# A change to a kernel

A Trainium2 kernel in raw Bass. Each change is traced through the code before it is run; then its result is given, and at the end why.

## The inputs

From the reference program:

~~~python
D_MODEL = 4096
BATCH = 1
SEQ = 256
DEPTH = 1
HEAD_DIM = 128
Q_BLOCK = 128
SUPER_LEN = 1024
ROPE_THETA = 10000.0
NORM_EPS = 1e-6
SB_HEADS = 4
DSA_HEADS = 4
DSA_KV_HEADS = 1
DSA_IDX_HEADS = 4
DSA_IDX_DIM = 64
DSA_TOPK = 256
NSA_HEADS = 4
NSA_KV_HEADS = 1
NSA_CMP_LEN = 32
NSA_CMP_STRIDE = 16
NSA_SLC_LEN = 32
NSA_N_SEL = 8
NSA_WINDOW = 512
NSA_FORCED_SCORE = 1e4
DIL_PATTERNS = ((128, 1), (512, 4), (2048, 16))
DIL_GROUPS = len(DIL_PATTERNS)
DIL_HEADS_PER_GROUP = 2
DIL_MAX_WINDOW = max(w for w, _ in DIL_PATTERNS)
N_BRANCHES = 4
GATE_RANK = 256
PEER_HEADS = 8
PEER_N_KEYS = 64
PEER_EXPERTS = PEER_N_KEYS ** 2
PEER_KEY_DIM = 128
PEER_TOPK = 16
SB_W = SB_HEADS * HEAD_DIM
DSA_Q_W = DSA_HEADS * HEAD_DIM
DSA_KV_W = DSA_KV_HEADS * HEAD_DIM
DSA_IQ_W = DSA_IDX_HEADS * DSA_IDX_DIM
NSA_Q_W = NSA_HEADS * HEAD_DIM
NSA_KV_W = NSA_KV_HEADS * HEAD_DIM
DIL_Q_W = DIL_GROUPS * DIL_HEADS_PER_GROUP * HEAD_DIM
DIL_KV_W = DIL_HEADS_PER_GROUP * HEAD_DIM
def setup_inputs(seed: int = 0) -> dict:
    key = jax.random.key(seed)
    ks = jax.random.split(key, 16)
    def nrm(k, shape, scale):
        return jax.random.normal(k, shape, jnp.float32) * scale
    return {
        'x': nrm(ks[0], (BATCH, SEQ, D_MODEL), 1.0),
        'norm_mix': 1.0 + nrm(ks[1], (DEPTH, D_MODEL), 0.02),
        'w_in': nrm(ks[2], (DEPTH, D_MODEL, IN_WIDTH), D_MODEL ** -0.5),
        'qk_gain': 1.0 + nrm(ks[3], (DEPTH, N_QK_GAINS, HEAD_DIM), 0.02),
        'nsa_pe': nrm(ks[4], (DEPTH, 2, NSA_CMP_LEN, HEAD_DIM), 0.1),
        'nsa_w1': nrm(ks[5], (DEPTH, 2, NSA_CMP_LEN, HEAD_DIM, HEAD_DIM), (NSA_CMP_LEN * HEAD_DIM) ** -0.5),
        'nsa_w2': nrm(ks[6], (DEPTH, 2, HEAD_DIM, HEAD_DIM), HEAD_DIM ** -0.5),
        'gate_down': nrm(ks[7], (DEPTH, D_MODEL, GATE_RANK), D_MODEL ** -0.5),
        'gate_up': nrm(ks[8], (DEPTH, N_BRANCHES, GATE_RANK, D_MODEL), GATE_RANK ** -0.5),
        'w_branch': nrm(ks[9], (DEPTH, BRANCH_WIDTH, D_MODEL), SB_W ** -0.5),
        'w_out': nrm(ks[10], (DEPTH, D_MODEL, D_MODEL), D_MODEL ** -0.5),
        'norm_ffn': 1.0 + nrm(ks[11], (DEPTH, D_MODEL), 0.02),
        'peer_wq': nrm(ks[12], (DEPTH, D_MODEL, PEER_HEADS * PEER_KEY_DIM), D_MODEL ** -0.5),
        'peer_subkeys': nrm(ks[13], (DEPTH, PEER_HEADS, 2, PEER_N_KEYS, PEER_KEY_DIM // 2), (PEER_KEY_DIM // 2) ** -0.5),
        'peer_u': nrm(ks[14], (DEPTH, PEER_EXPERTS, D_MODEL), D_MODEL ** -0.5),
        'peer_v': nrm(ks[15], (DEPTH, PEER_EXPERTS, D_MODEL), (PEER_HEADS * PEER_TOPK) ** -0.5),
    }
def setup_inputs(seed=0):
    import zlib
    import numpy as np
    out = dict(_drawn_inputs(seed))
    spreads = {}
    factors = {'norm_mix': 3.2, 'qk_gain': 8.0, 'nsa_pe': 3.708, 'norm_ffn': 23.199}
    for name, (base, spread) in spreads.items():
        noise = np.random.default_rng([zlib.crc32(name.encode()), seed]).standard_normal(out[name].shape)
        drawn = base * np.exp(spread * noise) if base else spread * noise
        out[name] = __import__('jax').numpy.asarray(drawn.astype(out[name].dtype))
    for name, factor in factors.items():
        out[name] = (out[name] * factor).astype(out[name].dtype)
    return out
~~~

## The kernel

This version passes the check below. Parts that the changes do not touch are left out, as marked.

~~~python
import numpy as np
import concourse.bass as bass
from concourse import mybir
F32 = mybir.dt.float32
F32R = mybir.dt.float32r
BF16 = mybir.dt.bfloat16
U32 = mybir.dt.uint32
ALU = mybir.AluOpType
ACT = mybir.ActivationFunctionType
AX = mybir.AxisListType.X
P = 128
S = 256
NT = S // P
D = 4096
KT = D // P
HD = 128
EPS = 1e-6
SCALE = HD ** -0.5
NEG = -1e38
TAKEN = -3e38
TINY = float(np.finfo(np.float32).tiny)
B_Q, B_K, B_KC, B_IQ, B_IK, B_IW, B_CG, B_VC, B_V = 0, 512, 640, 768, 1024, 1088, 1092, 1104, 1232
C_Q, C_VS, C_VW = 1360, 2128, 2256
D_Q, D_V = 2384, 3408
Z_COL = 3664
A_Q, A_V = 3920, 4944
NCOL = 5456
NG1 = 11
W1C = NCOL // NG1
assert NG1 * W1C == NCOL and W1C <= 512
SKEW = 512 - W1C
FIRST = NCOL - (NG1 - 1) * 512
def in_cols(g):
    return slice(max(FIRST + 512 * (g - 1), 0), FIRST + 512 * g)
def in_width(g):
    return 512 if g else FIRST
HEADS = {
    "b": (B_Q, 6, 5, ((0, 4, 0), (4, 5, 1))),
    "c": (C_Q, 6, 6, ((0, 4, 2), (4, 5, 4), (5, 6, 5))),
    "d": (D_Q, 8, 8, ((0, 6, 6), (6, 8, 7))),
}
OUT_COL = {"b": B_Q, "c": C_Q, "d": D_Q, "a": A_Q}
RING = 4
LEAD = RING - 1
CPG = KT // 2
GRP = D // 512
MERGE = ("b", "c", "d", "a")
MIX_K = {"b": 4, "c": 4, "d": 2, "a": 4}
CH_MIX = NG1 * CPG
MIX_CH, _c = {}, CH_MIX
for _b in MERGE:
    MIX_CH[_b] = _c
    _c += GRP * (1 + MIX_K[_b] // 2)
CH_OUT = _c
CH_WQ = CH_OUT + GRP * CPG
CH_U = CH_WQ + 2 * CPG
CH_V = CH_U + GRP * CPG
CH_END = CH_V + GRP * CPG
GN_MIX = NG1
GN_OUT = GN_MIX + 2 * 4 * GRP
GN_WQ = GN_OUT + GRP
GN_U = GN_WQ + 2
GN_V = GN_U + GRP
CH_F = CH_V + 2 * CPG
PAIRS = GRP // 2
FAST = (0, 2, 4, 6, 8, 10)
NF = len(FAST)
NCMP = (S - 32) // 16 + 1
PH, PK = 8, 16
KB = 1024
NX2 = 24
HOT = 8
ROUNDS = S // HOT
B_READY, C_READY, D_READY, A_READY = 51, 83, 131, 179
NORM_AT = {"b": 52, "c": 91, "d": 132}
NORM_STEP = {"b": 1, "c": 2, "d": 2}
TURNS = [(52, 0, "i", (0,)), (53, 1, "i", (1,)), (54, 2, "i", (2,)),
         (61, 2, "b", (5, 6)), (62, 3, "b", (0, 1)), (64, 2, "b", (2, 3)), (65, 3, "b", (4,)),
         (104, 3, "c", (0, 1)), (106, 2, "c", (2, 3)), (107, 3, "c", (4, 5)),
         (144, 2, "d", (0, 1)), (146, 2, "d", (2, 3)), (148, 2, "d", (4, 5)), (150, 2, "d", (6, 7)),
         (182, 0, "a", (0, 1)), (183, 1, "a", (2, 3)), (184, 2, "a", (4, 5)), (185, 3, "a", (6, 7))]
Z_TURN = 152
INDEX_AT = (57, 64)
INDEX_READ = (61, 70)
CMP_PART = (0, 1, 2, 3, 4, 5, 6, 7, 14, 15, 12, 13, 8, 9, 10, 11)
CMP_LOAD = {30: "a", 32: "b", 34: "c", 46: "d"}
CMP_SPLIT = [33 + 2 * k if k < 8 else 72 + 2 * (k - 8) for k in range(16)]
CMP_B = 66
CMP_HID = (69, 70, 83, 91)
CMP_OUT = 95
PASSES = [("b", 0, 0), ("b", 1, 0),
          ("c", 0, 1), ("c", 0, 2), ("c", 0, 0), ("c", 1, 1), ("c", 1, 2), ("c", 1, 0),
          ("d", 0, 0), ("d", 1, 0)]
PASS_AT = (75, 82, 110, 117, 124, 131, 138, 145, 157, 165)
STICK_Z, STICK_SUM, STICK_V = (189, 205), (201, 218), (213, 225)
STICK_ABS, STICK_EXP, STICK_LN, STICK_EXPS, STICK_HI = (192, 208), (195, 210), (198, 213), (210, 222), (216, 228)
STICK_MASK, STICK_ARG, STICK_W_AT, STICK_LO = (200, 215), (204, 221), (212, 224), (218, 229)
CONST_AT = 22
WARM = 13
ROWS_AT, SQUARES_X, FIRST_OUT = (18, 20, 23, 25), (22, 24, 27, 29), 31
SQUARES_H = (CH_WQ + 5, CH_WQ + 8, CH_WQ + 10, CH_WQ + 13)
ROW_WIDTHS = ((0, 1, 16), (1, 2, 8), (3, 4, 4), (7, 8, 2), (15, 1, 1))
NPAIR = sum(n * w for _, n, w in ROW_WIDTHS)
UNITS = 4
STEPS = 5 * UNITS + 1
TURN_Q, COPY_Q, SCORE_K, COPY_K = 2, 6, 6, 10
RANK_AT = CH_WQ + CPG + COPY_K + 1
SOFTMAX_AT = RANK_AT + (NT * PH // UNITS) * STEPS
PICKS_TURN = SOFTMAX_AT + 1
SCATTER_AT = PICKS_TURN + LEAD + 2
ROUND_AT = {SCATTER_AT + n + n // 11: n for n in range(ROUNDS)}
PUT_END = max(ROUND_AT) + LEAD + 1
WEIGH_AT = {max(PUT_END + 2 + q, CH_V + CPG // 2 + 3 + q - 14 if q >= 14 else 0): q for q in range(CPG)}
WMAT_LO_AT = {max(PUT_END + 4 + q, CH_V + q - 1) if q >= 4 else PUT_END + 4 + q: q for q in range(CPG)}
assert len(WEIGH_AT) == len(WMAT_LO_AT) == CPG and PUT_END + 4 < CH_V
def key_count(br, h, part):
    return NCMP if (br, part) == ("c", 0) else (h + 1) * P
STICK_W = S + S - P
def raw_parts(m4):
    one, two = CPG // RING, CH_MIX // RING
    return m4 + 1 + (min(max(m4 + 1 - one, 0), two - one) if isinstance(m4, int) else two - one)
def chunk_width(s):
    return in_width(s // CPG) if s < CH_MIX else 512
def fast_count(m, kp):
    return (m - 1) * NF + FAST.index(kp)
def first_part(br, part):
    return br != "c" or part == 1
def last_part(br, part):
    return br != "c" or part == 0
def build(nc, io):
    base = (nc.sbuf_base + 31) // 32 * 32
    XT0 = base
    RG0 = XT0 + 64 * KB
    MG0 = RG0 + 12 * RING * KB
    CN0 = MG0 + 32 * KB
    def at(name, shape, dt, off):
        return nc.alloc_sbuf_tensor_at(name, shape, dt, offset=off)
    cursor = [CN0]
    def const(name, shape, dt=F32):
        t = at(name, shape, dt, cursor[0])
        cursor[0] += (int(np.prod(shape[1:])) * 4 + 31) // 32 * 32
        assert cursor[0] <= nc.sbuf_usable_end, name
        return t
    xt_hi = at("xt_hi", [P, KT, S], F32R, XT0)
    xt_lo = at("xt_lo", [P, KT, S], F32R, XT0 + 32 * KB)
    w_raw = at("w_raw", [P, RING, 1024], F32, RG0)
    w_hi = at("w_hi", [P, RING, 1024], F32R, RG0 + 4 * RING * KB)
    w_lo = at("w_lo", [P, RING, 1024], F32R, RG0 + 8 * RING * KB)
    xt_raw = at("xt_raw", [P, KT, S], F32, MG0)
    rows = at("rows", [P, NT, D], F32, MG0)
    feat = {"c": at("feat_c", [P, 6, S], F32, MG0), "b": at("feat_b", [P, 7, S], F32, MG0 + 8 * KB),
            "d": at("feat_d", [P, 8, S], F32, MG0 + 8 * KB), "a": at("feat_a", [P, 8, S], F32, XT0),
            "i": at("idx_t", [P, 3, S], F32, MG0 + 16 * KB)}
    probs_of = [at(f"probs{h}", [P, 6, (h + 1) * P], F32, MG0 + 16 * KB) for h in range(NT)]
    probs_t = at("probs_t", [P, 2, 4, P], F32, MG0 + 22 * KB)
    sel_mask = at("sel_mask", [P, NT, S], F32, MG0 + 26 * KB)
    idx_tmp = at("idx_tmp", [P, S], F32, MG0 + 28 * KB)
    idx_sum = at("idx_sum", [P, S], F32, MG0 + 29 * KB)
    rope_tmp = at("rope_tmp", [P, 8 * HD], F32, MG0 + 28 * KB)
    ident = const("ident", [P, P])
    g_mix = const("g_mix", [P, KT])
    g_ffn = const("g_ffn", [P, KT])
    small = const("small", [P, 320])
    PJ0 = cursor[0]
    proj = const("proj", [P, NT, NCOL])
    row = NCOL * 4
    def over(name, shape, col):
        first = PJ0 + col * 4 // 512 * 512
        second = PJ0 + (row + col * 4 + (0 if col else 511)) // 512 * 512
        return at(name + "_hi", shape, F32R, first), at(name + "_lo", shape, F32R, second)
    warm = at("warm", [P, 5 * P], BF16, PJ0)
    ot = {b: over("ot_" + b, [P, NT, MIX_K[b], P], OUT_COL[b]) for b in MERGE}
    zt = over("zt", [P, NT, 2, P], D_Q + 512)
    tail0 = cursor[0]
    mix_rows = at("mix_rows", [P, 4, 4, NT, 32], F32, PJ0 + row)
    mix_blk = [at(f"mix_blk{i}", [P, 4, 256], F32, PJ0 + 4 * i * KB) for i in range(2)]
    mix_t = [at(f"mix_t{i}", [P, 4, 2, 2, NT, 32], F32, (PJ0 + row + 4 * KB, tail0 + 8 * KB)[i]) for i in range(2)]
    mix_d = [nc.dram_tensor(f"mix_blocks{i}", (4, 32, 4, 256), F32, kind="Internal").ap() for i in range(2)]
    causal = const("causal", [P, NT, S])
    cmp_bp = at("cmp_bp", [P, 2, 32, 3, NCMP], BF16, cursor[0])
    cmp_zero = at("cmp_zero", [P, P], BF16, cursor[0] + 2 * 32 * 3 * NCMP * 2)
    dil = const("dil", [P, NT, 3, S])
    gate = at("gate", [P, 2, NT, 512], F32, tail0)
    rope = const("rope", [P, 3, NT, 64])
    gains = const("gains", [P, 8, HD])
    cmp_mask = const("cmp_mask", [P, NT, NCMP])
    pe_t = const("pe_t", [P, 2, 32])
    cmp_w2 = const("cmp_w2", [P, 2, P])
    cmp_b = const("cmp_b", [P, 2, 32, NCMP])
    cmp_h = const("cmp_h", [P, 2, NCMP])
    def cmp_at(i):
        if i >= 14:
            return PJ0 + (i - 14) * row + in_cols(4).start * 4
        return MG0 + 2 * KB * (i - (8 if 8 <= i < 12 else 1 if i >= 12 else 0))
    cmp_in = {i: at(f"cmp_in{i}", [P, 4 * n, P], F32, cmp_at(i))
              for i, n in ((0, 4), (4, 4), (12, 2), (14, 1), (15, 1), (8, 4))}
    cmp_raw = [cmp_in[f][:, 4 * (i - f):4 * (i - f) + 4, :] for i in range(16)
               for f in (max(f for f in cmp_in if f <= i),)]
    cmp_pc = [at(f"cmp_pc{i}", [P, 3, 4, P], BF16, PJ0 + i // 4 * row + in_cols(5).start * 4 + i % 4 * 3 * KB)
              for i in range(8)]
    k_cmp = at("k_cmp", [NCMP, HD], F32, MG0 + 6 * KB)
    v_cmp = at("v_cmp", [NCMP, HD], F32, MG0 + 6 * KB + 512)
    k_sq = at("k_sq", [NCMP, HD], F32, MG0 + 7 * KB)
    kt_cmp = at("kt_cmp", [P, NCMP], F32, MG0 + 7 * KB + 512)
    stick_z = [at(f"stick_z{u}", [P, 2, STICK_W], F32, XT0 + (8 + 12 * u) * KB) for u in range(2)]
    stick_e = [at(f"stick_e{u}", [P, 2, STICK_W], F32, XT0 + (12 + 12 * u) * KB) for u in range(2)]
    stick_l = [at(f"stick_l{u}", [P, 2, STICK_W], F32, XT0 + (16 + 12 * u) * KB) for u in range(2)]
    strict = at("strict", [P, STICK_W], F32, XT0 + 32 * KB)
    tri = at("tri", [P, 2, P], F32, XT0 + 34 * KB)
    x2_hi = at("x2_hi", [P, NX2, S], F32R, PJ0)
    x2_lo = at("x2_lo", [P, NX2, S], F32R, PJ0 + NX2 * KB)
    x3_hi = at("x3_hi", [P, KT - NX2, S], F32R, XT0 + 40 * KB)
    x3_lo = at("x3_lo", [P, KT - NX2, S], F32R, XT0 + 48 * KB)
    cursor[0] = PJ0 + 2 * NX2 * KB
    key_v = const("key_v", [P, NT, PH, 2, PK])
    key_i = const("key_i", [P, NT, PH, 2, PK], U32)
    pair_v = const("pair_v", [P, NT, PH, PK])
    pair_i = const("pair_i", [P, NT, PH, PK], U32)
    picks = const("picks", [P, NT, 3, PH, PK])
    cand = const("cand", [P, UNITS, NPAIR])
    key_w = const("key_w", [P, 2, NPAIR])
    key_f = const("key_f", [P, UNITS, 2, PK])
    key_d = const("key_d", [P, UNITS, PK])
    pair_n = const("pair_n", [P, UNITS, PK], U32)
    pair_m = const("pair_m", [P, UNITS, PK], U32)
    pair_f = const("pair_f", [P, 2, UNITS, PK])
    row_at = const("row_at", [P, PK])
    fifteen = const("fifteen", [P, UNITS, PK], U32)
    iotas = const("iotas", [P, P])
    iota_h = const("iota_h", [P, P], BF16)
    square = at("square", [P, D], F32, XT0)
    peer_q = at("peer_q", [P, NT, PH * HD], F32, XT0)
    peer_qt = at("peer_qt", [P, PH, S], F32, XT0 + 8 * KB)
    subkeys = at("subkeys", [P, PH, P], F32, XT0 + 16 * KB)
    act_t = at("act_t", [P, KT // 2, 4, 2, NT, 32], F32, XT0)
    key_s = at("key_s", [P, NT, PH, 2, 64], F32, XT0 + 32 * KB)
    act_rows = at("act_rows", [P, 4, 4, NT, 32], F32, XT0 + 56 * KB)
    act_blk = at("act_blk", [P, 4, 256], F32, XT0 + 60 * KB)
    act_d = nc.dram_tensor("act_blocks", (4, 32, 4, 256), F32, kind="Internal").ap()
    T0 = PJ0 + 2 * NX2 * KB
    row_blk = at("row_blk", [P, 4, 256], F32, T0)
    row_t = at("row_t", [P, 4, 2, 2, NT, 32], F32, T0 + 4 * KB)
    row_rows = at("row_rows", [P, 4, 4, NT, 32], F32, T0 + 8 * KB)
    row_d = nc.dram_tensor("row_blocks", (4, 32, 4, 256), F32, kind="Internal").ap()
    kmaj = at("kmaj", [P, 2, S, 2], BF16, T0)
    gate_p = at("gate_p", [P, S, 3, 2], BF16, T0 + 2 * KB)
    hot_q = at("hot_q", [P, 3, HOT, 3, 32], BF16, T0 + 5 * KB)
    hot_1 = at("hot_1", [P, HOT, 32], BF16, T0 + 10 * KB)
    hot_c = [at(f"hot_c{i}", [P, HOT, P], BF16, XT0 + (32 + 2 * i) * KB) for i in range(3)]
    gate_r = at("gate_r", [P, 2, S], F32, XT0 + 38 * KB)
    look = at("look", [P, UNITS, PK, PK], F32, XT0 + 28 * KB)
    wmat = at("wmat", [P, KT, S], F32, MG0)
    h_rows = at("h_rows", [P, NT, D], F32, PJ0)
    s_raw = at("s_raw", [P, 4, NF, P], F32, PJ0 + 32 * KB)
    s_hi = at("s_hi", [P, 4, NF, P], F32R, MG0)
    s_lo = at("s_lo", [P, 4, NF, P], F32R, MG0 + 2 * NF * KB)
    t_raw = at("t_raw", [P, 2, 2, 512], F32, PJ0 + 32 * KB)
    t_hi = at("t_hi", [P, 2, 2, 512], F32R, PJ0 + 40 * KB)
    t_lo = at("t_lo", [P, 2, 2, 512], F32R, PJ0 + 48 * KB)
    sums = [at(f"sums{i}", [P, 512], F32, MG0 + (28 + 2 * i) * KB) for i in range(2)]
    assert 4 * NF <= 28 and PJ0 + 56 * KB <= nc.sbuf_usable_end
    used = [0]
    def piece(n, parts=P):
        used[0] += n
        return small[0:parts, used[0] - n:used[0]]
    rstd_x, ms_x, ms_h, rstd_h = piece(2), piece(4), piece(4), piece(2)
# ... lines 267 to 272 left out
    acc = nc.alloc_psum_tensor("acc", [P, 2, NT, 512], F32)
    side = nc.alloc_psum_tensor("side", [P, 4, 512], F32)
    def sems(*names):
        return [nc.alloc_semaphore(n) for n in names]
    raw_loaded = sems(*(f"raw_loaded{i}" for i in range(RING)))
    hi_ready, lo_ready, chunk_used = sems("hi_ready", "lo_ready", "chunk_used")
# ... lines 279 to 285 left out
    cmp_loaded = {n: nc.alloc_semaphore("cmp_loaded_" + n) for n in "abcd"}
# ... lines 287 to 314 left out
    t_made, t_hi_done, t_lo_done, t_used = sems("t_made", "t_hi_done", "t_lo_done", "t_used")
    half_done, pure_free, block_free, last_stored = sems("half_done", "pure_free", "block_free", "last_stored")
    gates_hi = nc.alloc_semaphore("gates_hi")
    h_stored, h_loaded, gates_put = sems("h_stored", "h_loaded", "gates_put")
    hot_c_ready, hot_q_ready, scattered = sems("hot_c_ready", "hot_q_ready", "scattered")
    wmat_ready, wmat_hi, wmat_lo = sems("wmat_ready", "wmat_hi", "wmat_lo")
    dve_chain, act_chain, pool_chain = sems("dve_chain", "act_chain", "pool_chain")
    def chain(eng, own):
        count = [0]
        def then(instruction):
            count[0] += 1
            instruction.then_inc(own, 1)
            eng.wait_ge(own, count[0])
        return then
    def put_part(n, g):
        return side[:, n % 2, :].rearrange("p (t g q) -> p g q t", g=2, q=32)[:, g]
    def pair_bank(i):
        return (GN_V + i) % 2
    def tile_rows(h):
        return slice(h * P, (h + 1) * P)
    def flat(ap):
        return ap.rearrange("p a b -> p (a b)")
    def by_block(tile):
        return tile.rearrange("p (h a j) -> p h a j", h=NT, a=4)
    def h_tile(k):
        if k < NX2:
            return x2_hi[:, k, :], x2_lo[:, k, :]
        return x3_hi[:, k - NX2, :], x3_lo[:, k - NX2, :]
    def row_part(q, j):
        return row_t[:, :, q % 2, j].rearrange("p a h j -> p h a j")
    def cmp_sums(w):
        return side[:, 2, 384 * w:384 * w + 5 * NCMP]
    def evacuated(eng, group):
        eng.wait_ge(bank_free[group % 2], group // 2 + 1)
        if group:
            eng.wait_ge(bank_free[(group - 1) % 2], (group - 1) // 2 + 1)
    def mix_place(slot):
        for b in MERGE:
            per = 1 + MIX_K[b] // 2
            if MIX_CH[b] <= slot < MIX_CH[b] + GRP * per:
                return b, (slot - MIX_CH[b]) // per, (slot - MIX_CH[b]) % per
    def mix_end(b, n):
        return MIX_CH[b] + (n + 1) * (1 + MIX_K[b] // 2) - 1
    MIX_OUT = {mix_end(b, n) + LEAD: (b, n) for b in MERGE for n in range(GRP)}
    GATE_OUT = {MIX_CH[b] + n * (1 + MIX_K[b] // 2) + LEAD: (b, n) for b in MERGE for n in range(GRP)}
    OUT_OUT = {CH_OUT + (n + 1) * CPG + LEAD: n for n in range(GRP)}
    MIX_BLOCK = {mix_end("a", n) + LEAD + 1: n for n in range(GRP)}
    MIX_STORE = {mix_end("a", n) + LEAD + 5 + i: (n, (2 * i, 2 * i + 1)) for n in range(GRP) for i in range(2)}
    MIX_LOAD = {mix_end("a", n) + LEAD + 8: n for n in range(GRP)}
    MIX_HI = {mix_end("a", n) + LEAD + 8: n for n in range(GRP)}
    ROW_HI = {}
# ... lines 366 to 369 left out
    BLOCK = LEAD + 1
    MOVE_OUT = (BLOCK + 2, BLOCK + 3)
    MOVE_IN = BLOCK + 5
    with nc.Block() as block:
        @block.sync
        def _(sp):
            def load(src, slot, width, used_by=None):
                if used_by is not None:
                    sp.wait_ge(lo_ready, used_by)
                sp.dma_start(w_raw[:, slot, 0:width], src).then_inc(raw_loaded[slot], 16)
            def load_xt(c):
                sp.dma_start(xt_raw[:, 2 * c:2 * c + 2, :], io["xt"][:, 2 * c:2 * c + 2, :]).then_inc(xt_loaded[c], 16)
# ... lines 382 to 385 left out
            def in_tile(chunk, cols):
                return io["w_in"][bass.ds(chunk, 1)].rearrange("a p (j n) -> (a p) j n", j=2)[:, :, cols]
# ... lines 388 to 414 left out
            def stream(first, last):
                with sp.Fori((first - CH_MIX) // RING, (last - CH_MIX) // RING) as g:
                    for c in range(RING):
                        load(io["stream"][bass.ds(g * RING + c, 1)].rearrange("a p n -> (a p) n"), c, 1024,
                             g * RING + (CH_MIX + c - RING + 1))
# ... lines 420 to 454 left out
        def _(pe):
# ... lines 456 to 489 left out
            def warm_up():
                pe.wait_ge(warm_ready, 1)
                for _ in range(WARM):
                    pe.matmul(side[:, 0, :], warm[:, 0:P], warm[:, P:5 * P], start=True, stop=True)
# ... lines 494 to 514 left out
            def xt(k, h):
                return xt_hi[:, k, tile_rows(h)], xt_lo[:, k, tile_rows(h)]
            def x2(k, h):
                if k < NX2:
                    return x2_hi[:, k, tile_rows(h)], x2_lo[:, k, tile_rows(h)]
                return x3_hi[:, k - NX2, tile_rows(h)], x3_lo[:, k - NX2, tile_rows(h)]
            def by_tile(pair):
                return lambda k, h: (pair[0][:, h, k, :], pair[1][:, h, k, :])
            def bank(parity, uses):
                if not (isinstance(uses, int) and uses == 0):
                    pe.wait_ge(bank_free[parity], uses)
# ... lines 526 to 590 left out
            def cmp_second():
                pe.wait_ge(cmp_act, 1)
                for w in range(2):
                    mm = pe.matmul(side[0:NCMP, 2, 128 * (w + 1):128 * (w + 2)], cmp_h[:, w, :], cmp_w2[:, w, :],
                                   start=True, stop=True)
                mm.then_inc(cmp_out, 1)
            def cmp_turn():
                pe.wait_ge(cmp_normed, 1)
                pe.transpose(side[:, 2, 64:64 + NCMP], k_cmp[:], ident[0:NCMP, 0:NCMP]).then_inc(cmp_turned, 1)
# ... lines 600 to 801 left out
            def group_one():
                bank((GN_V + 1) % 2, (GN_V + 1) // 2)
                for s in range(CH_V + CPG, CH_F):
                    c = s - CH_V - CPG
                    products((GN_V + 1) % 2, s, s % RING, xt, 2 * c, 512, c == 0, c == CPG - 1)
            def thrice(o, pair, moving, j, start, stop):
                pe.matmul(o, pair[0], moving[0][j], start=start, stop=False)
                pe.matmul(o, pair[1], moving[0][j], start=False, stop=False)
                return pe.matmul(o, pair[0], moving[1][j], start=False, stop=stop)
            def ring(slot):
                return [[w[:, slot, j * 512:(j + 1) * 512] for j in range(2)] for w in (w_hi, w_lo)]
            def wait_block(m, i, h):
                if m > 1:
                    pe.wait_ge(block_free, 4 * (m - 2) + 2 * i + h + 1)
                elif h == 0:
                    bank(pair_bank(i), (GN_V + 2 + i) // 2)
            def fast_products(m, kp):
                n, a = fast_count(m, kp), CH_F + (m - 1) * 2 * CPG + 2 * kp
                first, last = kp == FAST[0], kp == FAST[-1]
                wa, wb = ring(a % RING), ring((a + 1) % RING)
                q = FAST.index(kp)
                s_tile = [(s_hi[:, i, q, :], s_lo[:, i, q, :]) for i in range(4)]
                t = [[w[:, i // 2, i % 2, :] for i in range(4)] for w in (t_hi, t_lo)]
# ... lines 825 to 850 left out
                if first and m > 1:
                    pe.wait_ge(pure_free, m - 1)
                if first and m == 1:
                    pe.wait_ge(gates_put, ROUNDS)
# ... lines 855 to 892 left out
            for m in range(1, PAIRS):
                for kp in range(CPG):
                    if kp in FAST:
                        fast_products(m, kp)
                    else:
                        plain_products(m, kp)
        @block.scalar
        def _(act):
# ... lines 901 to 903 left out
            def hi(chunk, slot, width, m4):
                act.wait_ge(raw_loaded[slot], raw_parts(m4) * 16)
                if not (isinstance(chunk, int) and chunk < RING):
                    act.wait_ge(chunk_used, chunk - (RING - 1))
                nc.scalar.activation(w_hi[:, slot, 0:width], w_raw[:, slot, 0:width], ACT.Copy).then_inc(hi_ready, 1)
# ... lines 909 to 938 left out
            def z_hi():
                act.wait_ge(z_turned, 1)
                nc.scalar.activation(zt[0][:].rearrange("p a b c -> p (a b c)"), side[:, 2, :], ACT.Copy)\
                    .then_inc(z_hi_done, 1)
            def nsa_gates():
                evacuated(act, 2)
                act.wait_ge(attn_loaded, 96)
                nc.scalar.activation(nsa_gate.rearrange("p (a b) -> p a b", b=12), proj[:, :, B_CG:B_CG + 12],
                                     ACT.Sigmoid).then_inc(nsa_gate_ready, 1)
# ... lines 948 to 962 left out
            def cmp_next(k):
                act.wait_ge(cmp_r1, k + 1)
                nc.scalar.activation(flat(cmp_pc[k % 8][:, 1]), flat(cmp_raw[CMP_PART[k]]), ACT.Copy)\
                    .then_inc(cmp_p2, 1)
            def cmp_gelu():
                act.wait_ge(cmp_summed, 1)
                nc.scalar.activation(cmp_h[:], cmp_h[:], ACT.Gelu_apprx_tanh).then_inc(cmp_act, 1)
# ... lines 970 to 993 left out
            def out_hi(i):
                br, h, part = PASSES[i]
                act.wait_ge(pv_done, i + 1)
                nc.scalar.activation(flat(ot[br][0][:, h]), side[:, 3, 0:MIX_K[br] * P], ACT.Copy)\
                    .then_inc(out_hi_done, 1)
            def stick_flat(t):
                return flat(t[:])
            def stick_scale(u):
                act.wait_ge(stick_scores, u + 1)
                then(nc.scalar.activation(stick_z[u][:], side[:, 2 * u:2 * u + 2, 0:STICK_W], ACT.Copy, scale=SCALE))
                then(nc.scalar.activation(stick_flat(stick_l[u]), stick_flat(stick_z[u]), ACT.Abs))
            def stick_soft_exp(u):
                z = stick_flat(stick_l[u])
                then(nc.scalar.activation(z, z, ACT.Exp, scale=-1.0))
            def stick_soft_ln(u):
                z = stick_flat(stick_l[u])
                nc.scalar.activation(z, z, ACT.Ln, bias=1.0).then_inc(stick_soft, 1)
            def stick_exps(u):
                act.wait_ge(stick_arg, u + 1)
                nc.scalar.activation(stick_flat(stick_e[u]), stick_flat(stick_e[u]), ACT.Exp).then_inc(stick_exp, 1)
            def stick_out_hi(u):
                act.wait_ge(stick_out, u + 1)
                nc.scalar.activation(ot["a"][0][:, :, 2 * u:2 * u + 2, :],
                                     side[:, 2 * u, :].rearrange("p (r h t) -> p h r t", r=2, h=NT), ACT.Copy)\
                    .then_inc(stick_hi, 1)
# ... lines 1019 to 1085 left out
            def copy_queries(n):
                act.wait_ge(pq_turned, n + 1)
                nc.scalar.activation(flat(peer_qt[:, 2 * n:2 * n + 2, :]), side[:, n, :], ACT.Copy)\
                    .then_inc(pq_copied, 1)
# ... lines 1090 to 1095 left out
            def picks_exps():
                act.wait_ge(picks_shifted, 1)
                p = pair_v[:].rearrange("p a b c -> p (a b c)")
                nc.scalar.activation(p, p, ACT.Exp).then_inc(picks_exp, 1)
# ... lines 1100 to 1114 left out
            def wmat_hi_part(q):
                act.wait_ge(wmat_ready, q + 1)
                nc.scalar.activation(flat(xt_hi[:, 2 * q:2 * q + 2, :]), flat(wmat[:, 2 * q:2 * q + 2, :]), ACT.Copy)\
                    .then_inc(wmat_hi, 1)
# ... lines 1119 to 1211 left out
            def hi_half(chunk, slot):
                act.wait_ge(raw_loaded[slot], raw_parts(chunk // RING) * 16)
                act.wait_ge(chunk_used, chunk - (RING - 1))
                nc.scalar.activation(w_hi[:, slot, 512:1024], w_raw[:, slot, 512:1024], ACT.Copy).then_inc(hi_ready, 1)
# ... lines 1216 to 1223 left out
            for m in range(1, PAIRS):
                for kp in range(CPG):
                    s = CH_F + (m - 1) * 2 * CPG + 2 * kp
                    hi(s, s % RING, 1024, s // RING)
                    if kp in FAST:
                        hi_half(s + 1, (s + 1) % RING)
                        t_hi_part(m, kp)
# ... lines 1231 to 1233 left out
        def _(dve):
            then = chain(dve, dve_chain)
            def lo(chunk, slot, width):
                dve.wait_ge(hi_ready, chunk + 1)
                nc.vector.tensor_tensor(w_lo[:, slot, 0:width], w_raw[:, slot, 0:width],
                                        w_hi[:, slot, 0:width].bitcast(F32), ALU.subtract).then_inc(lo_ready, 1)
            def los(base_chunk, c0, c1, width=1024):
                for c in range(c0, c1):
                    lo(base_chunk + c, c % RING, width)
# ... lines 1243 to 1317 left out
            def cmp_rest(k):
                dve.wait_ge(cmp_p1, k + 1)
                raw = flat(cmp_raw[CMP_PART[k]])
                nc.vector.tensor_tensor(raw, raw, flat(cmp_pc[k % 8][:, 0]), ALU.subtract).then_inc(cmp_r1, 1)
            def cmp_last(k):
                dve.wait_ge(cmp_p2, k + 1)
                nc.vector.tensor_tensor(flat(cmp_pc[k % 8][:, 2]), flat(cmp_raw[CMP_PART[k]]),
                                        flat(cmp_pc[k % 8][:, 1]), ALU.subtract).then_inc(cmp_split, 1)
# ... lines 1326 to 1331 left out
            def cmp_squares():
                dve.wait_ge(cmp_out, 1)
                then(nc.vector.tensor_copy(k_cmp[:], side[0:NCMP, 2, 128:256]))
                then(nc.vector.tensor_tensor(k_sq[:], k_cmp[:], k_cmp[:], ALU.mult))
                nc.vector.tensor_reduce(k_ms, k_sq[:], AX, ALU.add).then_inc(cmp_square, 1)
            def cmp_norm():
                dve.wait_ge(cmp_rstd, 1)
                nc.vector.scalar_tensor_tensor(out=k_cmp[:], in0=k_cmp[:], scalar=k_rstd, in1=gains[0:NCMP, 3, :],
                                               op0=ALU.mult, op1=ALU.mult).then_inc(cmp_normed, 1)
            def cmp_copy():
                dve.wait_ge(cmp_turned, 1)
                nc.vector.tensor_copy(v_cmp[:], side[0:NCMP, 2, 256:384])
                nc.vector.tensor_copy(kt_cmp[:], side[:, 2, 64:64 + NCMP]).then_inc(cmp_ready, 1)
# ... lines 1345 to 1402 left out
            def z_lo():
                dve.wait_ge(z_hi_done, 1)
                nc.vector.tensor_tensor(zt[1][:].rearrange("p a b c -> p (a b c)"), side[:, 2, :],
                                        zt[0][:].rearrange("p a b c -> p (a b c)").bitcast(F32), ALU.subtract)\
                    .then_inc(z_lo_done, 1)
            def heads2(t):
                return t[:]
# ... lines 1410 to 1423 left out
            def stick_weigh(u):
                dve.wait_ge(stick_exp, u + 1)
                e2 = heads2(stick_e[u])
                nc.vector.tensor_tensor(e2, e2, strict2, ALU.mult).then_inc(stick_weights, 1)
# ... lines 1428 to 1496 left out
            def add_rows(g, ch0, parity, rows=rows):
                dve.wait_ge(chunk_used, g * CPG + (ch0 + CPG))
                for h in range(NT):
                    dst = rows[:, h, bass.ds(g * 512, 512)]
                    e = nc.vector.tensor_tensor(dst, acc[:, parity, h, :], dst, ALU.add)
                e.then_inc(bank_free[parity], 1)
# ... lines 1503 to 1597 left out
            def shift_picks():
                then(nc.vector.tensor_copy(soft_inv, pv[:, :, 0]))
                nc.vector.tensor_tensor(pv, pv, soft_inv.unsqueeze(2).broadcast_to([P, NT * PH, PK]), ALU.subtract)\
                    .then_inc(picks_shifted, 1)
# ... lines 1602 to 1631 left out
                if n:
                    dve.wait_ge(hot_q_ready, n)
                then(nc.vector.tensor_tensor(
                    hot_1[:].rearrange("p t (q d) -> p t q d", d=2),
                    kmaj[:, 1, t].unsqueeze(2).broadcast_to([P, HOT, 16, 2]),
                    iota_h[:, 0:32].rearrange("p (q d) -> p q d", d=2).unsqueeze(1).broadcast_to([P, HOT, 16, 2]),
                    ALU.is_equal))
                nc.vector.tensor_tensor(
                    hot_q[:, n % 3].rearrange("p t g (q d) -> p t g q d", d=2),
                    hot_1[:].rearrange("p t (q d) -> p t q d", d=2).unsqueeze(2).broadcast_to([P, HOT, 3, 16, 2]),
                    gate_p[:, t].unsqueeze(3).broadcast_to([P, HOT, 3, 16, 2]), ALU.mult).then_inc(hot_q_ready, 1)
                nc.vector.tensor_tensor(
                    hot_c[n % 3][:].rearrange("p t (c d) -> p t c d", d=2),
                    kmaj[:, 0, t].unsqueeze(2).broadcast_to([P, HOT, 64, 2]),
                    iota_h[:].rearrange("p (c d) -> p c d", d=2).unsqueeze(1).broadcast_to([P, HOT, 64, 2]),
                    ALU.is_equal).then_inc(hot_c_ready, 1)
            def add_gates(n):
                dve.wait_ge(gates_hi, n + 1)
                w = wmat[:, :, n * HOT:(n + 1) * HOT]
                nc.vector.tensor_tensor(w, put_part(n, 1), w, ALU.add).then_inc(gates_put, 1)
            def weigh_act(q):
                if q == 0:
                    dve.wait_ge(gates_put, ROUNDS)
                dve.wait_ge(act_moved, 32 * (q // 2 + 1))
                w = wmat[:, 2 * q:2 * q + 2, :].rearrange("p k (h a j) -> p k h a j", h=NT, a=4)
                nc.vector.tensor_tensor(w, w, act_t[:, q].rearrange("p a k h j -> p k h a j"), ALU.mult)\
                    .then_inc(wmat_ready, 1)
            def wmat_lo_part(q):
                dve.wait_ge(wmat_hi, q + 1)
                if q == 4:
                    dve.wait_ge(chunk_used, CH_V)
                if q == 12:
                    dve.wait_ge(act_stored, 64 * GRP)
                nc.vector.tensor_tensor(flat(xt_lo[:, 2 * q:2 * q + 2, :]), flat(wmat[:, 2 * q:2 * q + 2, :]),
                                        flat(xt_hi[:, 2 * q:2 * q + 2, :]).bitcast(F32), ALU.subtract)\
                    .then_inc(wmat_lo, 1)
            def between(s):
                for br, at_slot in NORM_AT.items():
                    i = s - at_slot
                    if 0 <= i < 8 * NORM_STEP[br] and i % NORM_STEP[br] == 0:
                        norm_piece(br, i // NORM_STEP[br])
                for h, at_slot in enumerate(INDEX_READ):
                    if s == at_slot:
                        read_index(h)
                    if at_slot < s <= at_slot + 4:
                        select(h, s == at_slot + 4)
                if s == CMP_B:
                    compressed_blocks()
                if CMP_B < s <= CMP_B + 2:
                    split_blocks(s - CMP_B - 1)
                if s - 1 in CMP_SPLIT:
                    cmp_rest(CMP_SPLIT.index(s - 1))
                if s - 4 in CMP_SPLIT:
                    cmp_last(CMP_SPLIT.index(s - 4))
                if s == CMP_HID[-1] + LEAD:
                    cmp_sum()
                if s == CMP_OUT + LEAD:
                    cmp_squares()
                if s == CMP_OUT + LEAD + 2:
                    cmp_norm()
                if s == CMP_OUT + LEAD + 6:
                    cmp_copy()
                if s == Z_TURN + LEAD + 1:
                    z_lo()
                for i, at_slot in enumerate(PASS_AT):
                    if s == at_slot + 3:
                        mask_scores(i)
                    if s == at_slot + 6:
                        normalise(i)
                    if s == at_slot + 11 and last_part(PASSES[i][0], PASSES[i][2]):
                        out_lo(i)
                if s in STICK_MASK:
                    stick_mask(STICK_MASK.index(s))
                if s in STICK_ARG:
                    stick_args(STICK_ARG.index(s))
                if s in STICK_W_AT:
                    stick_weigh(STICK_W_AT.index(s))
                if s in STICK_LO:
                    stick_out_lo(STICK_LO.index(s))
                if s in MIX_OUT:
                    merge(s, *MIX_OUT[s])
                if s in MIX_BLOCK:
                    block_mix(MIX_BLOCK[s])
                if s - 1 in MIX_HI:
                    mix_lo(MIX_HI[s - 1])
                if s - 1 in ROW_HI:
                    h_lo(ROW_HI[s - 1])
                if s - 2 in OUT_OUT:
                    block_rows(OUT_OUT[s - 2])
                n, at_slot = divmod(s - CH_U - CPG, CPG)
                if 0 <= n < GRP and at_slot == BLOCK:
                    block_act(n)
                if s in OUT_OUT:
                    dve.wait_ge(x_loaded[OUT_OUT[s]], 16)
                    add_rows(OUT_OUT[s], CH_OUT, (GN_OUT + OUT_OUT[s]) % 2)
                if RANK_AT <= s < SOFTMAX_AT:
                    rank((s - RANK_AT) // STEPS, (s - RANK_AT) % STEPS)
                if s == SOFTMAX_AT:
                    shift_picks()
                if s == SOFTMAX_AT + 2:
                    weigh_picks()
                if s == PICKS_TURN + LEAD + 1:
                    copy_picks()
                if s - 1 in ROUND_AT:
                    one_hots(ROUND_AT[s - 1])
                if s - LEAD - 1 in ROUND_AT:
                    add_gates(ROUND_AT[s - LEAD - 1])
                if s in WEIGH_AT:
                    weigh_act(WEIGH_AT[s])
                if s in WMAT_LO_AT:
                    wmat_lo_part(WMAT_LO_AT[s])
                if s == CH_V + CPG + LEAD:
                    dve.wait_ge(h_loaded, 64)
                    add_rows(0, CH_V, GN_V % 2, h_rows)
                if CH_F - 12 <= s < CH_F - 8:
                    s_sum(s - (CH_F - 12))
                if CH_F - 5 <= s < CH_F - 3:
                    s_lo_part(s - (CH_F - 5))
                if s == CH_F - 1:
                    t_sums(1, 0)
            def s_sum(i):
                x = wmat[:, 0:4 * NF].rearrange("p (q e j) (h t) -> p q e j h t", e=2, j=2, h=NT)[:, :, 0]
                a11, a21, a12, a22 = (x[:, :, j, h] for j in range(2) for h in range(NT))
                in0, in1, op = ((a21, a22, ALU.add), (s_raw[:, 0], a11, ALU.subtract),
                                (a11, a21, ALU.subtract), (a12, s_raw[:, 1], ALU.subtract))[i]
                if i == 0:
                    dve.wait_ge(wmat_lo, CPG)
                    dve.wait_ge(wmat_hi, CPG)
                e = nc.vector.tensor_tensor(s_raw[:, i], in0, in1, op)
                if i == 3:
                    e.then_inc(s_made, 1)
                else:
                    then(e)
            def s_lo_part(i):
                dve.wait_ge(s_hi_done, i + 1)
                out, raw, hi = (x[:, 2 * i:2 * i + 2].rearrange("p i q t -> p (i q t)") for x in (s_lo, s_raw, s_hi))
                nc.vector.tensor_tensor(out, raw, hi.bitcast(F32), ALU.subtract).then_inc(s_lo_done, 2)
            def t_sums(m, kp):
                n, s = fast_count(m, kp), CH_F + (m - 1) * 2 * CPG + 2 * kp
                a = s % RING
                if n == 0:
                    dve.wait_ge(s_lo_done, 4)
                else:
                    dve.wait_ge(t_lo_done, 2 * n)
                for i in range(2):
                    dve.wait_ge(raw_loaded[a + i], raw_parts(s // RING) * 16)
                nc.vector.tensor_tensor(
                    t_raw[:, 0], w_raw[:, a + 1, :].rearrange("p (j n) -> p j n", j=2), w_raw[:, a:a + 2, 0:512],
                    ALU.subtract).then_inc(t_made, 1)
                dve.wait_ge(t_made, 2 * n + 1)
                then(nc.vector.tensor_tensor(t_raw[:, 1, 0], w_raw[:, a + 1, 512:1024], t_raw[:, 0, 0], ALU.subtract))
                nc.vector.tensor_tensor(t_raw[:, 1, 1], w_raw[:, a, 512:1024], t_raw[:, 1, 0], ALU.subtract)\
                    .then_inc(t_made, 1)
            def t_lo_part(m, kp):
                n = fast_count(m, kp)
                for d in range(2):
                    dve.wait_ge(t_hi_done, 2 * n + d + 1)
                    nc.vector.tensor_tensor(flat(t_lo[:, d]), flat(t_raw[:, d]), flat(t_hi[:, d]).bitcast(F32),
                                            ALU.subtract).then_inc(t_lo_done, 1)
            def lo_half(chunk, slot):
                dve.wait_ge(hi_ready, chunk + 1)
                nc.vector.tensor_tensor(w_lo[:, slot, 512:1024], w_raw[:, slot, 512:1024],
                                        w_hi[:, slot, 512:1024].bitcast(F32), ALU.subtract).then_inc(lo_ready, 1)
            def block_rows_of(m, i, h):
                n = 2 * m + i
                return h_rows[:, h, n * 512:(n + 1) * 512]
            def add_pure(m, step):
                u, v = sums[0][:], sums[1][:]
                p1, p5, p6, p7 = (side[:, i, :] for i in range(4))
                if step == 0:
                    dve.wait_ge(t_used, m * NF)
                    c = block_rows_of(m, 0, 0)
                    nc.vector.tensor_tensor(c, p1, c, ALU.add)
                    then(nc.vector.tensor_copy(u, p1))
                elif step == 1:
                    then(nc.vector.tensor_tensor(u, p6, u, ALU.add))
                    then(nc.vector.tensor_tensor(v, p5, u, ALU.add))
                elif step == 2:
                    c = block_rows_of(m, 1, 0)
                    nc.vector.tensor_tensor(c, c, v, ALU.add)
                    then(nc.vector.tensor_tensor(u, p7, u, ALU.add))
                else:
                    c = block_rows_of(m, 0, 1)
                    nc.vector.tensor_tensor(c, c, u, ALU.add)
                    then(nc.vector.tensor_tensor(v, p5, u, ALU.add))
                    c = block_rows_of(m, 1, 1)
                    nc.vector.tensor_tensor(c, c, v, ALU.add).then_inc(pure_free, 1)
            def add_block(m, i, h):
                s = CH_F + m * 2 * CPG - 2 + i
                if h == 0:
                    dve.wait_ge(half_done, 2 * (m - 1) + i + 1)
                else:
                    dve.wait_ge(chunk_used, s + 1)
                c = block_rows_of(m, i, h)
                nc.vector.tensor_tensor(c, acc[:, pair_bank(i), h, :], c, ALU.add).then_inc(block_free, 1)
            def end_of_pair(m, i):
                if m == 0:
                    if i == 1:
                        add_rows(1, CH_V, pair_bank(1), h_rows)
                else:
                    for h in range(NT):
                        add_block(m, i, h)
            nc.vector.memset(warm[:], 0.0).then_inc(warm_ready, 1)
            nc.vector.memset(cmp_zero[:], 0.0).then_inc(zero_ready, 1)
            nc.vector.memset(half_exp, -0.5).then_inc(half_ready, 1)
            dve.wait_ge(g_mix_loaded, 16)
            for s in range(CH_V + 2 * CPG):
                if s < CPG:
                    for k in (2 * s, 2 * s + 1):
                        dve.wait_ge(xt_hi_done, k + 1)
                        nc.vector.scalar_tensor_tensor(
                            out=xt_lo[:, k, :], in0=xt_raw[:, k, :], scalar=g_mix[:, k:k + 1],
                            in1=xt_hi[:, k, :].bitcast(F32), op0=ALU.mult, op1=ALU.subtract).then_inc(xt_lo_done, 1)
                lo(s, s % RING, 2 * chunk_width(s))
                between(s)
            for m in range(1, PAIRS):
                for kp in range(CPG):
                    s = CH_F + (m - 1) * 2 * CPG + 2 * kp
                    if kp == 1:
                        end_of_pair(m - 1, 0)
                    lo(s, s % RING, 1024)
                    if kp in FAST:
                        lo_half(s + 1, (s + 1) % RING)
                        t_lo_part(m, kp)
                        continue
                    if kp == 1:
                        end_of_pair(m - 1, 1)
                    if kp in (13, 14):
                        add_pure(m, 2 * (kp - 13))
                    lo(s + 1, (s + 1) % RING, 1024)
                    if kp + 1 in FAST:
                        t_sums(m, kp + 1)
                    elif kp == CPG - 1 and m + 1 < PAIRS:
                        t_sums(m + 1, 0)
                    if kp in (13, 14):
                        add_pure(m, 2 * (kp - 13) + 1)
            for i in range(2):
                end_of_pair(PAIRS - 1, i)
        @block.gpsimd
        def _(pool):
            then = chain(pool, pool_chain)
            def rsqrt_mean(out, total, n, parts=P):
                w = out.shape[1]
                then(nc.gpsimd.tensor_scalar(out, total, 1.0 / n, EPS, ALU.mult, ALU.add))
                return nc.gpsimd.tensor_tensor(out, out, half_exp[0:parts, 0:w], ALU.pow)
            def row_rstd(rstd, ms, squares):
                pool.wait_ge(squares_done, squares)
                halves = ms.rearrange("p (h a) -> p h a", a=2)
                then(nc.gpsimd.tensor_tensor(rstd, halves[:, :, 0], halves[:, :, 1], ALU.add))
                rsqrt_mean(rstd, rstd, D).then_inc(rstd_ready, 1)
            def branch_rstd(br):
                for h in range(NT):
                    pool.wait_ge(head_ms_done, "bcd".index(br) * NT + h + 1)
                    n = HEADS[br][2]
                    rsqrt_mean(head_rstd[br, h][:, 0:n], head_ms[br, h][:, 0:n], HD).then_inc(head_rstd_done, 1)
            pool.wait_ge(half_ready, 1)
            row_rstd(rstd_x, ms_x, 4)
            branch_rstd("b")
            branch_rstd("c")
            pool.wait_ge(cmp_square, 1)
            rsqrt_mean(k_rstd, k_ms, HD, NCMP).then_inc(cmp_rstd, 1)
            branch_rstd("d")
            pool.wait_ge(chunk_used, CH_MIX)
            for s in range(NT):
                pool.dma_start(strict[:, s * S:S + s * P], io["strict"][:, s, s * P:S]).then_inc(stick_loaded, 16)
            pool.dma_start(tri[:], io["tri"]).then_inc(stick_loaded, 16)
            pool.wait_ge(gate_used, len(MERGE) * GRP)
            pool.dma_start(iotas[:], io["iotas"]).then_inc(iotas_loaded, 16)
            for i in range(2):
                pool.wait_ge(mix_moved[i], 16 * (GRP // 2))
            for n in range(GRP):
                pool.wait_ge(chunk_used, CH_OUT + 2 + 12 * n)
                pool.dma_start(rows[:, :, n * 512:(n + 1) * 512], io["x"][:, :, n * 512:(n + 1) * 512])\
                    .then_inc(x_loaded[n], 16)
            pool.wait_ge(chunk_used, CH_WQ)
            pool.dma_start(subkeys[:], io["subkeys"]).then_inc(subkeys_loaded, 16)
            row_rstd(rstd_h, ms_h, 8)
            evacuated(pool, GN_WQ - 1)
            for h in range(NT):
                pool.wait_ge(chunk_used, CH_WQ + CPG * (h + 1))
                pool.dma_start(io["h"][:, h, :], rows[:, h, :]).then_inc(h_stored, 16)
            pool.wait_ge(chunk_used, CH_V)
            pool.wait_ge(h_stored, 32)
            for q in range(4):
                pool.wait_ge(chunk_used, CH_V + 3 * q)
                pool.dma_start(h_rows[:, :, q * 1024:(q + 1) * 1024], io["h"][:, :, q * 1024:(q + 1) * 1024])\
                    .then_inc(h_loaded, 16)
            pool.wait_ge(h_loaded, 64)
            for n in range(GRP - 2):
                if n < 2:
                    pool.wait_ge(bank_free[(GN_V + n) % 2], (GN_V + n) // 2 + 1)
                else:
                    pool.wait_ge(block_free, 2 * (n - 1))
                pool.dma_start(io["out"][:, :, n * 512:(n + 1) * 512],
                               h_rows[:, :, n * 512:(n + 1) * 512]).then_inc(stored, 16)
            pool.wait_ge(stored, 16 * (GRP - 2))
def tiles(w, width):
    k, n = w.shape
    return (w.reshape(k // 256, 2, P, n // width, width).transpose(3, 0, 2, 1, 4)
            .reshape(n // width, k // 256, P, 2 * width))
def kernel(x, norm_mix, w_in, qk_gain, nsa_pe, nsa_w1, nsa_w2, gate_down, gate_up, w_branch, w_out,
           norm_ffn, peer_wq, peer_subkeys, peer_u, peer_v):
    import concourse.bacc as bacc
    from concourse.bass_utils import run_bass_kernel_spmd
    arr = {k: np.asarray(v) for k, v in dict(
        x=x, norm_mix=norm_mix, w_in=w_in, qk_gain=qk_gain, nsa_pe=nsa_pe, nsa_w1=nsa_w1, nsa_w2=nsa_w2,
        gate_down=gate_down, gate_up=gate_up, w_branch=w_branch, w_out=w_out, norm_ffn=norm_ffn,
        peer_wq=peer_wq, peer_subkeys=peer_subkeys, peer_u=peer_u, peer_v=peer_v).items()}
    f = np.float32
    widths = (512, 512, 512, 512, 128, 128, 256, 64, 4, 512, 128, 128, 128, 128, 128, 128, 12, 768, 256, 256)
    names = ("aq", "ak", "av", "bq", "bk", "bv", "biq", "bik", "biw", "cq", "ckc", "cvc", "cks", "cvs", "ckw", "cvw",
             "cg", "dq", "dk", "dv")
    col = dict(zip(names, np.split(arr["w_in"][0], np.cumsum(widths)[:-1], axis=1)))
    w1 = np.concatenate([col[n] for n in ("bq", "bk", "ckc", "biq", "bik", "biw", "cg", "cvc", "bv",
                                          "cq", "cks", "ckw", "cvs", "cvw", "dq", "dk", "dv")]
                        + [arr["gate_down"][0]] + [col[n] for n in ("aq", "ak", "av")], axis=1)
    wb = np.split(arr["w_branch"][0], (512, 1024, 1536), axis=0)
    parts = []
    for b in (1, 2, 3, 0):
        gu, w = tiles(arr["gate_up"][0, b], 512), tiles(wb[b], 512)
        parts.append(np.concatenate([gu, w], axis=1).reshape(-1, P, 1024))
    parts.append(tiles(arr["w_out"][0], 512).reshape(-1, P, 1024))
    parts.append(tiles(arr["peer_wq"][0], 512).reshape(-1, P, 1024))
    order = lambda w: w.reshape(64, 32, 2, D).transpose(1, 2, 0, 3).reshape(D, D)
    parts.append(tiles(order(arr["peer_u"][0]).T, 512).reshape(-1, P, 1024))
    parts.append(tiles(order(arr["peer_v"][0]), 512).reshape(-1, P, 1024))
    stream = np.concatenate(parts, axis=0)
    sk = np.zeros((P, PH, P), f)
    for b in range(2):
        sk[64 * b:64 * b + 64, :, 64 * b:64 * b + 64] = arr["peer_subkeys"][0, :, b].transpose(2, 0, 1)
    t = np.arange(S)
    d = t[:, None] - t[None, :]
    by_tile = lambda m: np.ascontiguousarray(m.reshape((NT, P) + m.shape[1:]).swapaxes(0, 1), dtype=f)
    keep = lambda m: np.where(m, 0.0, NEG).astype(f)
    dil = np.stack([keep((d >= 0) & (d <= w) & (d % r == 0)) for w, r in ((128, 1), (512, 4), (2048, 16))], axis=1)
    inv = f(10000.0) ** (-np.arange(0, HD, 2, dtype=f) / f(HD))
    ang = (t.astype(f)[:, None] * inv[None, :]).astype(f)
    rope = np.stack([by_tile(np.cos(ang)), by_tile(np.sin(ang)), by_tile(-np.sin(ang))], axis=1)
    k = np.arange(P)
    host = {
        "w_in": tiles(w1, W1C).reshape(-1, P, 2 * W1C),
        "stream": stream,
        "xt": arr["x"][0].T.reshape(KT, P, S).transpose(1, 0, 2),
        "x": arr["x"][0].reshape(NT, P, D).transpose(1, 0, 2),
        "g_mix": arr["norm_mix"][0].reshape(KT, P).T,
        "g_ffn": arr["norm_ffn"][0].reshape(KT, P).T,
        "gains": arr["qk_gain"][0].reshape(1, 8, HD),
        "cmp_w1": arr["nsa_w1"][0].transpose(0, 2, 1, 3),
        "cmp_w2": arr["nsa_w2"][0].transpose(1, 0, 2),
        "pe_t": arr["nsa_pe"][0].transpose(2, 0, 1),
        "subkeys": sk,
        "ident": np.eye(P, dtype=f),
        "iotas": np.broadcast_to(np.arange(P, dtype=f), (P, P)),
        "causal": by_tile(keep(d >= 0)),
        "dil": by_tile(dil),
        "strict": by_tile((d > 0).T.astype(f)),
        "rope": rope,
        "tri": np.stack([-(k[:, None] >= k[None, :]).astype(f), -np.ones((P, P), f)], axis=1),
        "cmp_mask": by_tile(keep(t[:, None] >= 16 * np.arange(NCMP)[None, :] + 31)),
    }
    host = {n: np.ascontiguousarray(a) for n, a in host.items()}
    nc = bacc.Bacc("TRN2", target_bir_lowering=False, num_devices=1)
    io, maps = {}, {}
    for n, a in host.items():
        io[n] = nc.dram_tensor("in_" + n, a.shape, F32, kind="ExternalInput").ap()
        maps["in_" + n] = a
    out = nc.dram_tensor("out_h", (1, S, D), F32, kind="ExternalOutput").ap()
    io["h"] = nc.dram_tensor("h_rows_d", (P, NT, D), F32, kind="Internal").ap()
    io["out"] = out.rearrange("a (h p) d -> p (a h) d", p=P)
    io["gains"] = io["gains"].rearrange("a g d -> a (g d)").broadcast_to([P, 8 * HD]).rearrange("p (g d) -> p g d", d=HD)
    build(nc, io)
    r = run_bass_kernel_spmd(nc, [maps], core_ids=[0])
    return r.results[0]["out_h"]
~~~

## The check

Each version is built for the chip and then run in the instruction-level simulator with its race detector on. The run must end, and the outputs must be finite and agree with the reference within bounds. A version can fail by a data race, a semaphore race, a deadlock, NaN or inf, wrong values, a read of memory that it has not written, or a refusal by the build. The simulator fills memory that was never written with NaN and refuses most reads of bytes that still belong to an earlier tile.

## Change 1, to the kernel above

~~~diff
--- before.py
+++ after.py
@@ -63,7 +63,7 @@
 GN_V = GN_U + GRP
 CH_F = CH_V + 2 * CPG
 PAIRS = GRP // 2
-FAST = (0, 2, 4, 6, 8, 10)
+FAST = (0, 2, 4, 6, 8, 10, 12)
 NF = len(FAST)
 NCMP = (S - 32) // 16 + 1
 PH, PK = 8, 16
@@ -1856,15 +1856,17 @@
                         continue
                     if kp == 1:
                         end_of_pair(m - 1, 1)
-                    if kp in (13, 14):
-                        add_pure(m, 2 * (kp - 13))
+                    if kp == CPG - 1:
+                        add_pure(m, 0)
+                        add_pure(m, 1)
                     lo(s + 1, (s + 1) % RING, 1024)
+                    if kp == CPG - 1:
+                        add_pure(m, 2)
+                        add_pure(m, 3)
                     if kp + 1 in FAST:
                         t_sums(m, kp + 1)
                     elif kp == CPG - 1 and m + 1 < PAIRS:
                         t_sums(m + 1, 0)
-                    if kp in (13, 14):
-                        add_pure(m, 2 * (kp - 13) + 1)
             for i in range(2):
                 end_of_pair(PAIRS - 1, i)
         @block.gpsimd
~~~

### Trace

1. The diff, hunk by hunk.
 - `FAST` gains 12, so `NF` goes from 6 to 7. It touches `s_raw`, `s_hi`, `s_lo`, `fast_count`, the counts of `t_made`, `t_hi_done`, `t_lo_done`, `t_used`, and the fast/plain split at kp=12.
 - In the DVE loop, `add_pure` steps 0 and 1 move to kp=15, before `lo(s + 1)`. Steps 2 and 3 move to kp=15, after it and before `t_sums(m + 1, 0)`. They touch `side` banks 0-3, `sums`, `h_rows`, `pure_free`, `dve_chain`.

2. Do the larger tiles collide? `s_hi` is 4*7*128*4 = 14336 B, at MG0 to MG0+14 KiB. `s_lo` starts at MG0+2*7 KiB and ends at MG0+28 KiB, exactly where `sums[0]` begins. `assert 4 * NF <= 28` holds with 28. `s_raw` runs from PJ0+32 to PJ0+46 KiB, under `t_raw` (32-40) and part of `t_hi` (40-48). The first `t_sums` does `dve.wait_ge(s_lo_done, 4)`, after the last read of `s_raw` by `s_lo_part`, and ACT's `t_hi` conversion needs `t_made`. `h_rows` ends at PJ0+32 KiB. No collision.

3. Does `s_sum` select the right tiles? `wmat[:, 0:28]` splits as q=7, e=2, j=2. With e=0, q=6 gives tiles 24 and 25, which are kp=12. The waits for `wmat_lo` and `wmat_hi` at CPG cover all sources. `s_hi` and `s_lo` overwrite `wmat` only after `s_made`, the last sum. Tiles 28-31, under `sums`, are not read by it. This closes.

4. Counts for `t_*`. For m=1, kp=0, n=0; kp=12 gives n=6; m=2, kp=0 gives n=7. At kp=11 the plain path calls `t_sums(m, 12)`, with `t_lo_done` wait 12 and `t_made` wait 13. At kp=15, m=1, `t_sums(2, 0)` waits for `t_lo_done` 14, reached by seven `t_lo_part` calls. Chunk slots for kp=12 are consecutive: s is even, so `a` is 0 or 2 and `a:a+2` stays inside RING. The PE body is partly left out, but it takes `q` from `FAST.index(kp)`.

5. Can `add_pure(m, 0)` deadlock? It waits `t_used >= 7*m`. By kp=15 DVE has issued every `lo` through kp=14, `lo_half` and `t_lo_part` for kp=12, and `lo(s)` of kp=15. The seventh fast product needs only those. `lo(s + 1)` comes later but serves kp=15. PE asks `pure_free >= m - 1` only at the first fast product of the next pair. No cycle is visible.

6. Order inside `add_pure` when the steps are adjacent. Step 0 ends with a chained copy to `u`; both instructions of step 1 are chained; step 2 reads `v` and then chains the write of `u`; step 3 writes `v` after that wait. Reads of `u` and `v` always follow a wait. This closes.

7. Who orders the `h_rows` updates against `add_block`? The last instruction of step 3 writes block (m,1,1) and does `.then_inc(pure_free, 1)`; DVE does not wait on it. The Trainium skill's VectorE page says the DRAIN does not make a same-engine read-after-write safe and that a semaphore removes the stale read. Is there one, indirectly?
 - Before the change, step 3 ran at kp=14. Then `lo(s)` and `lo(s + 1)` of kp=15 followed, PE consumed them, and `add_block` waited on `half_done` or `chunk_used`. That chain came after the write.
 - After it, for m below 7, `t_sums(m + 1, 0)` follows and does `dve.wait_ge(t_made, 2 * n + 1)` on a later DVE instruction. Covered.
 - For m = PAIRS-1 = 7, the `elif` is false, so no `t_sums` follows. The last `lo(s + 1)` stands before steps 2 and 3.

8. The tail for m=7. After step 3, DVE issues `add_block(7,0,0)`, `(7,0,1)`, `(7,1,0)`, `(7,1,1)`. Their waits are `half_done` 13, a `chunk_used`, `half_done` 14, and the final `chunk_used`. PE raises these with no wait on DVE later than the last `lo_ready`, which DVE issued before step 2; `pure_free` is awaited on PE only when a next pair starts. The three `block_free` increments are not awaited by DVE. Hence `add_block(7,1,1)` reads and rewrites `h_rows[:, 1, 15*512:16*512]` with no wait ordering it after step 3's write. The blocks (7,0,0), (7,1,0) and (7,0,1) are each followed by a chained wait inside `add_pure`, so they are covered.

9. Is such a pair treated as unordered here? The code waits on DVE's own completions for this kind of dependence: `weigh_act` waits `gates_put`, `s_sum` waits `wmat_lo`, `t_sums` waits `t_made`. Three other operations lie between, so values may come out right, but no semaphore orders the pair.

10. Weighing. Sizes, indices, counts and progress close. The remaining fault is the read-after-write on the last block of the last pair, present on every schedule because no wait exists. The forecast is that the race detector reports it on `h_rows`, between the last `add_pure(7, 3)` addition and `add_block(7,1,1)`. Some doubt remains over whether the detector credits queue order over three intervening instructions.

Verdict before the run: it fails with a data race (chance of passing: 27 in 100).

### Result

The version failed with a data race.

~~~text
RaceCondition: Single-core race (core 0)
READ(h_rows_168) without proper synchronization with prior op WRITE(h_rows_168) which is DVE instruction #1850, but this READ is only synchronized with DVE instructions through #1849.
Prior Instruction I-19369 : DVE TensorTensor wait:S[dve_chain]>=431 out=[dt.float32@h_rows_168_set+7680:[[8192, 128], [1, 512]]] in=[dt.float32@h_rows_168_set+7680:[[8192, 128], [1, 512]], dt.float32@sums1_176_set:[[512, 128], [1, 512]]] op=AluOpType.add  update:S[pure_free]++1
Current Instruction I-19377 : DVE TensorTensor wait:S[chunk_used]>=680 out=[dt.float32@h_rows_168_set+7680:[[8192, 128], [1, 512]]] in=[dt.float32@acc_set+512:[[2048, 128], [1, 512]], dt.float32@h_rows_168_set+7680:[[8192, 128], [1, 512]]] op=AluOpType.add  update:S[block_free]++1
~~~

## Trying a fix

Step 8 found this pair, but GRP = 8 makes PAIRS 4: it is add_pure(3, 3) then add_block(3, 1, 1). I-19369 writes at 4096 + 7*512 = 7680; I-19377 waits only for chunk_used 680. A DVE wait for its pure_free increment is missing.

~~~diff
--- before.py
+++ after.py
@@ -1823,4 +1823,5 @@
                 else:
                     dve.wait_ge(chunk_used, s + 1)
+                dve.wait_ge(pure_free, m)
                 c = block_rows_of(m, i, h)
                 nc.vector.tensor_tensor(c, acc[:, pair_bank(i), h, :], c, ALU.add).then_inc(block_free, 1)
~~~

Each add_pure(m, 3) raises pure_free once, so count m means the write to block (m, 1, 1) has ended. All four steps of pair m come before its add_block calls, and the next increment comes after them, so the wait can neither hang nor race. Space and other counts stay. The reported read is nearly last on DVE, so little later can be hidden; the value comparison is the main risk. Chance of passing: 90 in 100.

The patched version passed the check.

The run confirms that no reported race is left and that the values agree; the patched version was not run on a chip. The patch cures the fault for the check and undoes nothing of change 1. Only the call for block (3, 1, 1) needs the wait: for pairs 1 and 2 the `t_made` wait in `t_sums(m + 1, 0)` already covers the write, and the other three blocks of each pair are covered by chained waits in `add_pure`. The remaining calls carry a wait that they do not need. A wait on `pure_free` at the end of step 3 in `add_pure` would be another place.

## Why change 1 failed

The deciding rule behind the message: a DVE read needs a wait or an explicit drain that covers the earlier DVE write, and queue order earns no credit. In the passing kernel step 3 ran at kp=14, and the two `lo` calls of kp=15 carried the order through PE. The Trainium skill's VectorE page also says that DRAIN alone is not safe, but it measured that one intervening DVE op removes the staleness.

On a chip. Only the checker objects to this; by the code and the pages no harm to the result on a chip follows (not run).

The trace in hindsight. The forecast was right, and steps 7 and 8 decided it. The pair index 7 is false wherever it stands in steps 7, 8 and 10; the pair indices in steps 4 and 5 are right. Step 8's `add_block(7,...)` calls and its blocks (7,0,0), (7,1,0) and (7,0,1) belong to pair 3. Step 7 has "m = PAIRS-1 = 7"; PAIRS is 4, so m=3, and "for m below 7" should read m below 3. Step 8's "`half_done` 13" and "14" should be 5 and 6, and its "`h_rows[:, 1, 15*512:16*512]`" should be `7*512:8*512`, since each half of `h_rows` has only 4096 columns. Step 10's "`add_pure(7, 3)`" is `add_pure(3, 3)`. Steps 5, 7 and 8 lean on PE lines that are left out, and steps 2 and 3 on ScalarE lines that are left out. Step 10's doubt is settled: the checker gives no credit for queue order across three intervening operations.

To carry over. When work is moved past the last instruction that another engine waits for, check on the final trip that a later same-engine read of its output still has a wait covering the write, because a following iteration's wait may have hidden the gap.
